# Windowed attention block with adaptive normalisation, then a convolution block

A Trainium2 kernel in Tile, and a series of changes to it. Each change is traced through the code, then its result is given.

The kernel normalises and modulates the tokens, then runs 16 attention heads in 4 key groups over 8 query blocks each; a query block sees its own and its neighbouring key blocks plus two context blocks. For every step `scores` fills PSUM and forms the softmax, `transposes` copies the turned probabilities into 128-column blocks of `pthi` and `ptlo` as high and low parts, and once per half head `pv` multiplies them by the values, gates the result and stores it in the DRAM tile `ozd`. Projection matmuls for later heads are generators in `fillq`, advanced a few matmuls at a time by `fill`; near the end `early_proj` advances the output projection `proj_attn` in the same way. Most working buffers come from page pools in which every page is a tag with one slot. Reads and writes are ordered by dependences tracked in the order of the code, so a load waits only for stores that the code issues before it.

## The inputs

The reference program's inputs, by name, type and shape:

~~~text
x: float32 [1, 1024, 1024]
c: float32 [1, 1024]
ctx: float32 [1, 256, 1024]
c_ctx: float32 [1024]
ada_w: float32 [2, 1024, 3072]
ada_b: float32 [2, 3072]
norm_g: float32 [2, 1024]
attn_w_in: float32 [1, 1024, 5120]
attn_sink: float32 [1, 16]
attn_w_out: float32 [1, 2048, 1024]
conv_w_in: float32 [1, 1024, 6144]
conv_b_in: float32 [1, 6144]
conv_dw_w: float32 [1, 31, 2048]
conv_dw_b: float32 [1, 2048]
conv_ln_g: float32 [1, 2048]
conv_ln_b: float32 [1, 2048]
conv_w_out: float32 [1, 2048, 1024]
final_g: float32 [1024]
~~~

## The kernel

This version passes the check below. Parts that the changes do not touch are left out, as marked.

~~~python
from contextlib import ExitStack
from collections import deque
import numpy as np
import concourse.bass as bass
import concourse.tile as tile
from concourse import mybir
from concourse._compat import with_exitstack
F32 = mybir.dt.float32
F32R = mybir.dt.float32r
AF = mybir.ActivationFunctionType
ALU = mybir.AluOpType
P = 128
D = 1024
T = 1024
CT = 256
KT = D // P
NH = 16
NG = 4
HD = 128
AW = NH * HD
KW = NG * HD
CW = 2 * D
NJ = CW // P
TAPS = 31
EPS = 1e-6
SCALE = HD ** -0.5
NEG = -1.0e30
TB = T // P
ADA_FP = ()
FILL = 12
DEFER = 6
EARLY = 2
FIRST = 5
EARLY_ROWS = 7
EARLY_FROM = 3
KEEP = 8
BYBLOCK = 3
ZV = (1, 4, 7)
P_COST = 1.5
D_COST = 0.75
JSPLIT = 15
ZFROM = 8
EA = 2
LOWS = 5
LATE_FROM = 7
LN_AT = (1, 6, 7)
LN1_AT = ((0, 2), (1, 0), (1, 1))
class Pages:
    def __init__(self, pool, n, tag, words):
        self.pool, self.tag, self.words = pool, tag, words
        self.free_ = deque(range(n))
        self.at = {}
        self.count = 0
    def alloc(self, dt, shape=None, name="pg"):
        if not self.free_:
            raise RuntimeError(str([t[1].name for t in self.at.values()]))
        i = self.free_.popleft()
        self.count += 1
        t = self.pool.tile([P] + list(shape or [self.words]), dt, tag=f"{self.tag}{i}",
                           name=f"{name}_{self.tag}_{self.count}", bufs=1)
        self.at[id(t)] = (i, t)
        return t
    def free(self, *ts):
        for t in ts:
            i, _ = self.at.pop(id(t))
            self.free_.append(i)
class InOrder:
    def __init__(self, tc, eng):
        self.tc, self.eng, self.on = tc, eng, False
    def __getattr__(self, name):
        f = getattr(self.eng, name)
        def call(*a, **k):
            r = f(*a, **k)
            return self.tc.keep_in_program_order(r) if self.on else r
        return call
# ... lines 76 to 83 left out
):
    nc = tc.nc
    V, A, G, PE, SY = (InOrder(tc, e) for e in (nc.vector, nc.scalar, nc.gpsimd, nc.tensor, nc.sync))
    def pin(which):
        for k, e in zip("VAGPS", (V, A, G, PE, SY)):
            e.on = k in which
    PSUM = bass.MemoryType.PSUM
    cpool = ctx_stack.enter_context(tc.tile_pool(name="cpool", bufs=1))
    pgpool = ctx_stack.enter_context(tc.tile_pool(name="pages", bufs=1))
    hfpool = ctx_stack.enter_context(tc.tile_pool(name="halves", bufs=1))
    ps = ctx_stack.enter_context(tc.tile_pool(name="ps", bufs=2, space=PSUM))
    dr = ctx_stack.enter_context(tc.tile_pool(name="dr", bufs=1, space=bass.MemoryType.DRAM))
# ... lines 96 to 98 left out
    def nm(s):
        uid[0] += 1
        return f"{s}_{uid[0]}"
    def ps_s():
        return ps.tile([P, 1024], F32, tag="s", name=nm("pss"), bufs=2)
    oflip = [0]
    def ps_o(i=None):
        if i is None:
            oflip[0] ^= 1
            i = oflip[0]
        return ps.tile([P, 512], F32, tag=f"o{i}", name=nm("pso"), bufs=1)
    def ps_g():
        return ps.tile([P, 512], F32, tag="g", name=nm("psg"), bufs=2)
    flip = [0]
    def ps_og():
        flip[0] ^= 1
        return ps_o() if flip[0] else ps_g()
    def ctile(shape, dt, name):
        return cpool.tile(shape, dt, tag=name, name=name, bufs=1)
    def small(shape, dt=F32, name="sm", bufs=2):
        return cpool.tile(shape, dt, tag=f"{name}", name=nm(name), bufs=bufs)
    def act(out, in_, func, **kw):
        return A.activation(out=out, in_=in_, func=func, **kw)
    def tt(eng, out, a, b, op):
        return eng.tensor_tensor(out=out, in0=a, in1=b, op=op)
    def stt(out, in0, scalar, in1, op0, op1):
        return V.scalar_tensor_tensor(out=out, in0=in0, scalar=scalar, in1=in1, op0=op0, op1=op1)
    def split_lo(eng, lo, full, hi):
        return tt(eng, lo, full, hi.bitcast(F32), ALU.subtract)
    idsel = ctile([P, P + 2], F32, "ident")
# ... lines 129 to 140 left out
    G.memset(ones, 1.0)
    def rstd_of(ssum, n, width, part=None):
        return rstd_end(rstd_root(ssum, n, width, part), width)
    def rstd_root(ssum, n, width, part=None):
        ms = small([P, width], name=f"ms{width}")
        if part is None:
# ... lines 147 to 162 left out
    def mm3(o, wh, wl, rh, rl, start, stop):
        PE.matmul(o, wh, rh, start=start, stop=False)
        PE.matmul(o, wh, rl, start=False, stop=False)
        PE.matmul(o, wl, rh, start=False, stop=stop)
    class WStream:
        def __init__(self, srcs, nraw=2, lo_eng=None, hp=False):
            self.hp = hp
            self.srcs = srcs
            self.raw, self.hl = {}, {}
            self.nl = self.ns = 0
            self.nraw = nraw
            self.lo_eng = lo_eng or (lambda i: V)
# ... lines 175 to 204 left out
        def need(self, i):
            while self.ns <= i:
                self.load()
                self.split()
            return self.hl[i]
        def done(self, i):
            pg.free(*self.hl.pop(i))
    def wcol(c0):
        return k_win[c0 // P]
    wk = [wcol(AW + g * P) for g in range(NG)]
    wv = [wcol(AW + KW + g * P) for g in range(NG)]
    chunks = []
    cidx = {}
    def add_chunk(key, src):
        cidx[key] = len(chunks)
        chunks.append(src)
    for key, src in (("k", 0), wk[0]), (("q", 0), wcol(0)), (("v", 0), wv[0]):
        add_chunk(key, src)
    for h in range(NH):
        add_chunk(("z", h), wcol(AW + 2 * KW + h * P))
        if h + 1 < NH:
            add_chunk(("q", h + 1), wcol((h + 1) * P))
        if h % 4 == 3 and h + 1 < NH:
            add_chunk(("k", h // 4 + 1), wk[h // 4 + 1])
            add_chunk(("v", h // 4 + 1), wv[h // 4 + 1])
    wsA = WStream(chunks, nraw=4, lo_eng=lambda i: V if i < 4 else G)
    R = {}
    araw = {}
    def ada_load(kt):
        if kt % 2 == 0:
            R[kt // 2] = hp.alloc(F32, None, "arow")
        araw[kt] = [pg.alloc(F32, [4, 256], "araw") for _ in range(2)]
        for i in range(2):
            SY.dma_start(out=araw[kt][i], in_=k_ada[kt, i])
    def load_rows(src, n):
        ts = [pg.alloc(F32, [1024], "x") for _ in range(n)]
        for i in range(n):
            SY.dma_start(out=ts[i], in_=src[i * P:(i + 1) * P, :])
        return ts
    zer_pg = hp.alloc(F32, None, "zer")
    zer_r = pg.alloc(F32R, [1024], "zerr")
    zer = zer_pg[:, 0:512]
    G.memset(zer, 0.0)
    V.tensor_copy(zer_r[:, 0:512], zer)
    idle = ps_s()[:, 0:512]
    def spin(n):
        for _ in range(n):
            PE.matmul(idle, zer_r[:, 0:P], zer_r[:, 0:512], start=True, stop=True)
# ... lines 253 to 263 left out
    tp = ps_g()
    PE.transpose(tp[:, 0:48], crow, ident[0:48, 0:48])
    act(cs, tp[:, 0:16], AF.Silu)
    V.tensor_copy(vt[:, 96:112], tp[:, 16:32])
    bcol = ctile([P, 16], F32, "bcol")
    V.tensor_copy(bcol[:, 0:8], tp[:, 32:40])
    V.tensor_scalar(out=bcol[:, 8:16], in0=tp[:, 40:48], scalar1=1.0, scalar2=None, op0=ALU.add)
    hp.free(crow_pg)
    xs1 = load_rows(x[0, 512:1024], 4)
    ada_load(6)
    ada_load(7)
    cx = load_rows(ctx[0], 2)
    vec_pg = pg.alloc(F32, [P], "vecs")
    SY.dma_start(out=vec_pg, in_=k_vecs)
    xt1 = [pg.alloc(F32, [2, 512], "xt") for _ in range(4)]
    for i in range(4):
        SY.dma_start(out=xt1[i], in_=k_xt[i])
    act(small([P, 1], name="warm", bufs=1), cs[:, 0:1], AF.Sqrt, scale=0.0)
    for t in (pthi, ptlo):
        for b in (0, 21):
            V.tensor_copy(t[:, b], zer[:, 0:P])
    c32 = pg.alloc(F32, [KT, 32], "c32")
    csv = cs.rearrange("p (r k) -> p k r", r=2)
    G.memset(c32, 0.0)
    V.tensor_copy(c32[:, :, 0:2], csv)
    hp.free(zer_pg)
    def square(t, ss, eng):
        junk = pg.alloc(F32, [1024], "junk")
        if eng is A:
            act(junk, t, AF.Square, accum_out=ss)
        else:
            V.tensor_tensor_reduce(out=junk, in0=t, in1=t, scale=1.0, scalar=0.0, op0=ALU.mult, op1=ALU.add,
                                   accum_out=ss)
        pg.free(junk)
    def sums(ts, engs):
        ss = small([P, len(ts)], name=f"ssx{len(ts)}", bufs=2)
        for i, eng in enumerate(engs):
            square(ts[i], ss[:, i:i + 1], eng)
        return ss
    def scale_rows(ts, r, engs):
        for i, eng in enumerate(engs):
            if eng is A:
                act(ts[i], ts[i], AF.Copy, scale=r[:, i:i + 1])
            else:
                eng.tensor_scalar(out=ts[i], in0=ts[i], scalar1=r[:, i:i + 1], scalar2=1.0, op0=ALU.mult, op1=ALU.mult)
# ... lines 309 to 311 left out
    def modulated(psrc, dsts, s, b, n, lo_eng, twice=False):
        f = pg.alloc(F32, [1024], "hf")
        if twice is True:
            act(dsts[0][0], psrc, AF.Identity, scale=s, bias=b)
        if twice == "A":
            act(f[:, 0:n], psrc, AF.Identity, scale=s, bias=b)
        else:
            V.tensor_scalar(out=f[:, 0:n], in0=psrc, scalar1=s, scalar2=b, op0=ALU.mult, op1=ALU.add)
        for dh, dl, view in dsts:
            if twice is not True:
                act(dh, view(f), AF.Copy)
            split_lo(lo_eng, dl, view(f), dh)
        pg.free(f)
    def ada_mm(kt):
        o = ps_o(0)[:, 0:256]
        for i in range(2):
            for k in range(4):
                PE.matmul(o[32 * k:32 * k + 32], c32[:, 4 * i + k, :], araw[kt][i][:, k], start=i == 0, stop=i == 1,
                          tile_position=(0, 32 * k))
        pg.free(*araw.pop(kt))
        if kt == KT - 1:
            pg.free(c32)
        return o
    def ada_row(kt):
        o = ada_mm(kt)
        V.tensor_copy(R[kt // 2][:, kt % 2 * 256:kt % 2 * 256 + 256], o)
    def ada_cols(kt):
        rw, m = R[kt // 2], mods[kt]
        cps = ps_o(1)
        for j in range(2):
            c0 = kt % 2 * 256 + j * P
            PE.matmul(cps[:, 2 * j:2 * j + 2], rw[:, c0:c0 + P], sel, start=True, stop=True)
        if kt % 2:
            hp.free(R.pop(kt // 2))
        with tc.high_priority():
            V.tensor_scalar(out=m[:, 0], in0=cps[:, 0:2], scalar1=bcol[:, kt:kt + 1], scalar2=None, op0=ALU.add)
            V.tensor_scalar(out=m[:, 1], in0=cps[:, 2:4], scalar1=bcol[:, 8 + kt:9 + kt], scalar2=vt[:, 96 + kt:97 + kt],
                            op0=ALU.add, op1=ALU.mult)
    def turn(ts, kt, bank):
        tp = bank()
        for i in range(len(ts)):
            PE.transpose(tp[:, i * P:(i + 1) * P], ts[i][:, kt * P:(kt + 1) * P], ident)
        return tp
    def turn_scaled(kt, done=0, between=None):
# ... lines 356 to 365 left out
    def x_tile(tp, kt, half, eng):
        Hh.append(pg.alloc(F32R, [1024], "hh"))
        Hl.append(pg.alloc(F32R, [1024], "hl"))
        sl = slice(half * 512, half * 512 + 512)
        m = mods[kt]
        with tc.high_priority():
            modulated(tp, [(Hh[kt][:, sl], Hl[kt][:, sl], lambda f: f[:, 0:512])], m[:, 1, 0:1], m[:, 0, 0:1], 512, eng, True)
    xf1 = {}
    def x_f(kt):
        xf1[kt] = f = pg.alloc(F32, [1024], "hf")
        stt(f[:, 0:512], xt1[kt // 2][:, kt % 2], mods[kt][:, 1, 0:1], rb1, ALU.mult, ALU.mult)
        if kt % 2:
            pg.free(xt1[kt // 2])
    def x_h(kt):
        act(Hh[kt][:, 512:1024], xf1[kt][:, 0:512], AF.Identity, bias=mods[kt][:, 0, 0:1])
    def x_l(kt):
        stt(Hl[kt][:, 512:1024], xf1[kt][:, 0:512], mods[kt][:, 0, 0:1], Hh[kt][:, 512:1024].bitcast(F32), ALU.add,
            ALU.subtract)
        pg.free(xf1.pop(kt))
# ... lines 385 to 392 left out
    def x_mm(kt, half, acc, which, parts=range(3)):
        sl = slice(half * 512, half * 512 + 512)
        for n in which:
            w = wsA.hl[n]
            for p in parts:
                PE.matmul(acc[n], w[p // 2][:, kt], (Hl if p == 1 else Hh)[kt][:, sl],
                          start=kt == 0 and p == 0, stop=kt == KT - 1 and p == 2)
    def turn_vecs():
        tp = ps_o()
        PE.transpose(tp[:, 0:P], vec_pg, ident)
        V.tensor_copy(vt[:, 0:96], tp[:, 0:96])
        V.tensor_copy(abt, tp[:, 96:P])
        pg.free(vec_pg)
# ... lines 406 to 439 left out
    def second():
        scale_rows(xs0[2:4], r0[:, 2:4], (A, A))
        ada_row(2)
# ... lines 443 to 455 left out
    for kt in range(2, KT):
# ... lines 457 to 466 left out
        if nx < KT:
            ada_cols(nx)
            if kt == 5:
                r1 = rstd_end(root1, 4)
            x_tile(tp, nx, 0, V)
        else:
# ... lines 473 to 483 left out
        if kt == 5:
            rps = ps_o(1)
            for b in range(4):
                PE.matmul(rps[:, b * P:b * P + P], r1[:, b:b + 1].to_broadcast([P, P]), ident, start=True, stop=True)
            rb_pg = hp.alloc(F32, None, "rb")
            rb1 = rb_pg[:, 0:512]
            act(rb1, rps, AF.Copy)
            for i in range(2):
                square(cx[i], ssc[:, i:i + 1], A)
# ... lines 493 to 500 left out
    def vt_split(vf, n, dh, dl):
        tp = ps_o(*vbank)
        for i in range(n // P):
            PE.transpose(tp[:, i * P:(i + 1) * P], vf[:, i * P:(i + 1) * P], ident)
        t3 = tp[:, 0:n].rearrange("p (a b) -> p a b", b=P)
        act(dh, t3, AF.Copy)
        split_lo(V, dl, t3, dh)
    mask_pg = pg.alloc(F32, [1024], "mask")
    mask = mask_pg[:, 0:768]
    SY.dma_start(out=mask[:, 0:640], in_=k_mask)
    SY.dma_start(out=sink, in_=attn_sink.partition_broadcast(P).rearrange("p o h -> p (o h)"))
    V.tensor_scalar(out=nsink, in0=sink, scalar1=-1.0, scalar2=None, op0=ALU.mult)
    ozd = dr.tile([NH, P, T], F32, tag="ozd", name="ozd")
    gd = [dr.tile([1, D], F32, tag=f"gd{i}", name=f"gd{i}") for i in range(2)]
    mod1 = ctile([P, 16], F32, "mod1")
    acc_a = mask_pg[:, 768:1024]
    ada_raw = [cpool.tile([P, n], F32, tag=t, name=t + "_raw", bufs=1)[:, 0:256]
               for t, n in (("dww", NJ * TAPS), ("wsum", NJ * 16))]
    anchor = []
    anchor_p = []
    anchor_a = []
    def after(ins, anchor=anchor):
        if anchor:
            tc.add_manual_dep(ins.ins, anchor[0].ins.name, mybir.DependencyInfo(
                mybir.DependencyClass.NoSync, mybir.DependencyReason.DATA), reason="behind the softmax")
    def ada_rest():
        todo = [(l, c0) for l, c0 in [(0, 2048 + 256 * i) for i in range(4)] + [(1, 256 * i) for i in range(12)]]
        todo = [(l, c0, kt) for l, c0 in todo for kt in range(KT)]
        def load(i):
            l, c0, kt = todo[i]
            SY.dma_start(out=ada_raw[i % 2], in_=ada_w[l, kt * P:(kt + 1) * P, c0:c0 + 256])
        load(0)
        bank = ps_o(1)
        acc, o = bank[:, 0:256], bank[:, 256:512]
        for i, (l, c0, kt) in enumerate(todo):
            if i + 1 < len(todo):
                load(i + 1)
            raw = ada_raw[i % 2]
            if kt == 0:
                after(V.tensor_scalar(out=acc, in0=raw, scalar1=cs[:, kt:kt + 1], scalar2=None, op0=ALU.mult))
                for b in range(2):
                    col = (c0 - 2048 if l == 0 else 1024 + c0) // P + b
                    bs = slice(b * P, b * P + P)
                    stt(acc[:, bs], ident, abt[:, col:col + 1], acc[:, bs], ALU.mult, ALU.add)
            else:
                after(stt(acc, raw, cs[:, kt:kt + 1], acc, ALU.mult, ALU.add))
            yield
            if kt < KT - 1:
# ... lines 549 to 564 left out
    NK = NJ // 2
    wolA, wolC = (dr.tile([2, NK, P, 2, 512], F32, tag=n, name=n) for n in ("wolA", "wolC"))
    def pair_rows(ap, m, kk):
        return ap[kk * 256:kk * 256 + 256, m * 512:m * 512 + 512].rearrange("(a p) n -> p a n", p=P)
    made = []
    def store():
        while made:
            dst, raw = made.pop()
            SY.dma_start(out=dst, in_=raw)
            pg.free(raw)
    def low_parts():
# ... lines 576 to 578 left out
        def load(i):
            if i < len(items):
                raws[i] = pg.alloc(F32, [2, 512], "low")
                SY.dma_start(out=raws[i], in_=items[i][0])
        for i, (_, dst) in enumerate(items):
            load(i)
            raw = raws.pop(i)
            store()
            yield "open"
            for b in range(2):
                after(act(his[:, b], raw[:, b], AF.Copy), anchor_a)
                after(split_lo(G, raw[:, b], raw[:, b], his[:, b]), anchor_p)
                if b == 0:
                    yield "open"
# ... lines 593 to 599 left out
    def proj_attn():
        st, oz = {}, {}
        todo = {"load": 0, "split": 0}
        def load(i):
# ... lines 604 to 609 left out
            if m == 0:
                f = pg.alloc(F32, [2, 512], "ozf")
                SY.dma_start(out=f, in_=ozd[2 * kk:2 * kk + 2, :, h * 512:h * 512 + 512].rearrange("a p n -> p a n"))
                oz[(h, kk)] = f
        def split(i):
            s, kk = seqB[i]
            h, m = subs[s]
            w, wl = st[i]
            wh = pg.alloc(F32R, [2, 512], "woh")
            act(wh, w, AF.Copy)
            pg.free(w)
            st[i] = (wh, wl)
            if m == 0:
                f = oz[(h, kk)]
                oh, ol = pg.alloc(F32R, [2, 512], "ozh"), pg.alloc(F32R, [2, 512], "ozl")
                act(oh, f, AF.Copy)
                split_lo(V, ol, f, oh)
                pg.free(f)
                oz[(h, kk)] = (oh, ol)
        def ahead(i, nl, ns):
            while todo["load"] <= min(i + nl, len(seqB) - 1):
                load(todo["load"])
                todo["load"] += 1
            while todo["split"] <= min(i + ns, len(seqB) - 1):
                split(todo["split"])
                todo["split"] += 1
        def block(s, kk, b, acc, w, o):
            for e in range(2):
                lh, ll = (t[:, e, b * P:b * P + P] for t in o)
                for a, c in ((lh, w[0]), (lh, w[1]), (ll, w[0])):
                    PE.matmul(acc, a, c[:, e], start=kk == 0 and e == 0 and a is lh and c is w[0],
                              stop=kk == NK - 1 and e == 1 and a is ll)
                    yield
        for i in range(EA):
            ahead(i, 0, -1)
            yield
        ahead(0, 1, 0)
        yield
        banks = {4: ps_g(), 5: ps_g()}
        for i in range(EARLY_ROWS):
            ahead(i, EA, min(1, EARLY_ROWS - 1 - i))
            for b in range(2):
                yield from block(0, i, b, banks[4 + b], st[i], oz[(0, i)])
        yield "early"
        ta, tb = ps_s(), ps_s()
        for i in range(4):
            banks[i] = (ta, tb)[i // 2][:, i % 2 * 512:i % 2 * 512 + 512]
        held = []
        xr = None
        for i, (s, kk) in enumerate(seqB):
            h, m = subs[s]
            acc = [banks[b] for b in ((4, 5, 0, 1), (2, 3, 4, 5), (0, 1, 4, 5), (2, 0, 3, 1))[s]]
            ahead(i, EA, 0)
            if kk == 4:
                xr = [pg.alloc(F32, [2, 512], "xr") for _ in range(2)]
                for b in range(4):
                    SY.dma_start(out=xr[b // 2][:, b % 2],
                                 in_=x[0, (4 * h + b) * P:(4 * h + b + 1) * P, m * 512:m * 512 + 512])
            w, o = st.pop(i), oz[(h, kk)]
            if i >= len(seqB) - BYBLOCK:
                ahead(i, EA, 1)
                held.append((kk, w, o))
                bgA(s, kk)
# ... lines 673 to 679 left out
                continue
            for b in range(2 if i < EARLY_ROWS else 0, 4):
                run(block(s, kk, b, acc[b], w, o))
                if b == 2:
                    ahead(i, EA, 1)
            pg.free(*w)
            if m:
                pg.free(*oz.pop((h, kk)))
            bgA(s, kk)
            if kk == NK - 1:
# ... lines 690 to 692 left out
    def evac0(s, b, acc, xr):
        h, m = subs[s]
        ns = slice(m * 512, m * 512 + 512)
        rows = slice((4 * h + b) * P, (4 * h + b + 1) * P)
        if b % 2 == 0:
            x1[(m, b // 2)] = pg.alloc(F32, [2, 512], "x1")
        if m == 0:
            x1[b] = small([P, 2], name="ssf", bufs=8)
        t, ss = x1[(m, b // 2)][:, b % 2], x1[b]
        tt(V, t, acc, gbc0[0][:, ns], ALU.mult)
        tt(G if b % 2 and s < len(subs) - 1 else V, t, t, xr[b // 2][:, b % 2], ALU.add)
        if b % 2:
            pg.free(xr[b // 2])
# ... lines 706 to 739 left out
    x1d = dr.tile([T, D], F32, tag="x1d", name="x1d")
# ... lines 741 to 743 left out
    def early_proj():
        pg.free(*Hh, *Hl, cos, sin)
        for v in projA:
            if v == "early":
                break
            yield
    kvt = {}
    qt = {}
    zt = {}
    def gemm_half(wc, half, o):
        wh, wl = wc
        sl = slice(half * 512, half * 512 + 512)
        for kt in range(KT):
            PE.matmul(o, wh[:, kt], Hh[kt][:, sl], start=kt == 0, stop=False)
            yield
            PE.matmul(o, wh[:, kt], Hl[kt][:, sl], start=False, stop=False)
            yield
            PE.matmul(o, wl[:, kt], Hh[kt][:, sl], start=False, stop=kt == KT - 1)
            yield
    def rope(o, sl, d, ropes=None, hold=None):
        qe, qs = (hp.alloc(F32, None, "rope") for _ in range(2))
        m = (hp if ropes is None else pg).alloc(F32, None, "rope")
        e, w, r = qe[:, 0:512], qs[:, 0:512], m[:, 0:512]
        act(e, o, AF.Copy)
        queue = A if ropes is None else SY
        queue.dma_start(out=w[0:64], in_=e[64:128])
        queue.dma_start(out=w[64:128], in_=e[0:64])
        first = tt(V, r, o, cos[:, sl], ALU.mult)
        tt(G, w, w, sin[:, sl], ALU.mult)
        def add(behind=None):
            i = tt(G if ropes is None and hold is None else V, r, r, w, ALU.add)
            if behind:
                after(i, [behind])
            act(d[0][:, sl], r, AF.Copy)
        def low():
            split_lo(G if ropes is None else V, d[1][:, sl], r, d[0][:, sl])
            hp.free(qe, qs)
            (hp if ropes is None else pg).free(m)
        def rest(behind):
            add(behind)
            low()
        if hold is not None:
            while hold:
                hold.pop()(first)
            hold.append(rest)
        elif ropes is None:
            add()
            low()
        else:
            ropes.extend((add, low))
    vlate = {}
    def finish(kind, n, half, o, d, ropes=None, hold=None):
        sl = slice(half * 512, half * 512 + 512)
        if kind in "kv" and half == 2:
            c = kvt[n][2]
            if kind == "k":
                act(c[:, 0], o[:, 0:CT], AF.Copy)
                i = split_lo(V, c[:, 1], o[:, 0:CT], c[:, 0])
                while hold:
                    hold.pop()(i)
                return None
        if kind in "qk":
            return rope(o, sl, d, ropes, hold)
        if kind == "z":
            act(d[:, sl], o, AF.Tanh, scale=0.5)
            stt(d[:, sl], d[:, sl], 1.0, o, ALU.add, ALU.mult)
            return None
        w = CT if half == 2 else 512
        f = hp.alloc(F32, None, "vf")
        act(f[:, 0:w], o[:, 0:w], AF.Copy)
        def tail():
            if half == 2:
                vt_split(f, CT, *(c[:, i].rearrange("p (a b) -> p a b", b=P) for i in (2, 3)))
            else:
                vt_split(f, 512, *(t[:, half * 4:half * 4 + 4] for t in d))
            hp.free(f)
        return tail
    def target(kind, n):
        if kind == "q":
            qt[n] = d = (pg.alloc(F32R, [1024], "qh"), pg.alloc(F32R, [1024], "ql"))
        elif kind == "k":
            kvt[n] = [pg.alloc(F32R, [1024], "kh"), pg.alloc(F32R, [1024], "kl"), pg.alloc(F32R, [4, CT], "kvc")]
            d = kvt[n][0:2]
        elif kind == "v":
            kvt[n] += [pg.alloc(F32R, [TB, P], "vh"), pg.alloc(F32R, [TB, P], "vl")]
            d = kvt[n][3:5]
        else:
            zt[n] = d = pg.alloc(F32, [1024], "zs")
        return d
    def gemm_ctx(wc, o):
        for kt in range(KT):
            h, l = (t[:, kt % 4] for t in Hc[kt // 4])
            for a, b in ((0, h), (0, l), (1, h)):
                PE.matmul(o[:, 0:CT], wc[a][:, kt], b, start=kt == 0 and a == 0 and b is h, stop=kt == KT - 1 and a == 1)
                yield
    PARTS = {"q": (0, 1), "z": (0, 1), "k": (0, 1, 2), "v": (2, 0, 1)}
    def job(key):
        kind, n = key
        i = cidx[key]
        wc = wsA.need(i)
        d = target(kind, n)
        wsA.load()
        late = None
        hold = [] if kind == "k" else None
        for half in PARTS[kind]:
            o = ps_g()
            gh = gemm_ctx(wc, o) if half == 2 else gemm_half(wc, half, o)
            for m, _ in enumerate(gh):
                yield
                if m == DEFER - 1 and late:
                    late()
            if half == PARTS[kind][0] and wsA.ns <= i + 1:
                wsA.split()
                wsA.load()
            late = finish(kind, n, half, o, d, hold=hold)
        if late:
            vlate[n] = late
        wsA.done(i)
        if key == ("v", NG - 1):
            for t in Hc:
                pg.free(*t)
    def run(gen):
        for _ in gen:
            pass
    fillq = deque()
    finished = set()
    def fill(n, until=None):
        while n > 0 and fillq and until not in finished:
            try:
                next(fillq[0][1])
                n -= 1
            except StopIteration:
                finished.add(fillq.popleft()[0])
    def enqueue(key):
        fillq.append((key, job(key)))
    ptile = {}
    def scores(h, qb):
        g = h // 4
        q = qt[h]
        kk = kvt[g]
        c = kk[2]
        k0, k1 = max(qb - 1, 0), min(qb + 1, TB - 1)
        nw = (k1 - k0 + 1) * P
        s = ps_s()
        w0 = 512 - nw
        qsl = slice(qb * P, qb * P + P)
        ksl = slice(k0 * P, k0 * P + nw)
        for n, (a, b) in enumerate(((0, 0), (0, 1), (1, 0))):
            PE.matmul(s[:, w0:512], q[a][:, qsl], kk[b][:, ksl], start=n == 0, stop=n == 2)
            PE.matmul(s[:, 512:768], q[a][:, qsl], c[:, b], start=n == 0, stop=n == 2)
        p = pg.alloc(F32, [1024], "p")
        sc8 = small([P, 3], name="sc", bufs=6)
        nmx, l0, ri = (sc8[:, i:i + 1] for i in range(3))
        w = nw + CT
        act(p[:, w:w + 1], nsink[:, h:h + 1], AF.Copy)
        sc = dict(scale=-SCALE, scalar=nsink[:, h:h + 1], op0=ALU.add, op1=ALU.min, accum_out=nmx)
        if qb == TB - 1:
            V.tensor_tensor_reduce(
                out=p[:, 0:w].rearrange("p (a b) -> p a b", a=2),
                in0=s[:, w0:768].rearrange("p (a b) -> p a b", a=2),
                in1=mask.rearrange("p (a b) -> p a b", a=2)[:, :, 0:256],
                **sc)
        else:
            V.tensor_tensor_reduce(out=p[:, 0:w], in0=s[:, w0:768], in1=mask[:, 640 - w:640], **sc)
        act(p[:, 0:w + 1], p[:, 0:w + 1], AF.Exp, bias=nmx, scale=-1.0, accum_out=l0)
        V.reciprocal(ri, l0)
        anchor_p[:] = [G.tensor_scalar(out=p[:, 0:w], in0=p[:, 0:w], scalar1=ri, scalar2=1.0, op0=ALU.mult, op1=ALU.mult)]
        ptile[(h, qb)] = p
    def transposes(h, qb):
        p = ptile.pop((h, qb))
        k0, k1 = max(qb - 1, 0), min(qb + 1, TB - 1)
        nb = k1 - k0 + 1
        tb = ps_s()
        ql = qb % 4
        rels = []
        for kb in range(k1, k0 - 1, -1):
            rel = 1 - (kb - qb)
            rels.append(rel)
            PE.transpose(tb[:, rel * P:(rel + 1) * P], p[:, (kb - k0) * P:(kb - k0 + 1) * P], ident)
        for i in range(2):
            PE.transpose(tb[:, (3 + i) * P:(4 + i) * P], p[:, (nb + i) * P:(nb + i + 1) * P], ident)
        pg.free(p)
        tv = tb[:, 0:640].rearrange("p (a b) -> p a b", b=P)
        for r0, r1 in (((0, 2), (3, 5)) if qb == 0 else ((1, 5),) if qb == TB - 1 else ((0, 5),)):
            b0 = 1 + ql + 4 * r0
            bs = slice(b0, b0 + 4 * (r1 - r0 - 1) + 1, 4)
            anchor_a[:] = [act(pthi[:, bs], tv[:, r0:r1], AF.Copy)]
            anchor[:] = [split_lo(V, ptlo[:, bs], tv[:, r0:r1], pthi[:, bs])]
    def pv(h, half):
        g = h // 4
        c, vh, vl = kvt[g][2:5]
        o = ps_o(0)
        q0 = half * 4
        work = [(*(c[:, n, i * P:i * P + P] for n in (2, 3)), slice(13 + 4 * i, 17 + 4 * i), slice(0, 512)) for i in range(2)]
        for kb in range(max(q0 - 1, 0), min(q0 + 4, TB - 1) + 1):
            qa, qz = max(kb - 1, q0), min(kb + 1, q0 + 3)
            b0 = 1 + 4 * (1 - (kb - qa)) + (qa - q0)
            n = qz - qa + 1
            if n == 1 and kb > qa:
                work.append((vh[:, kb], vl[:, kb], slice(0, 5, 4), slice(256, 512)))
            elif n == 1:
                work.append((vh[:, kb], vl[:, kb], slice(9, 22, 12), slice(0, 256)))
            else:
                work.append((vh[:, kb], vl[:, kb], slice(b0, b0 + 5 * (n - 1) + 1, 5),
                             slice((qa - q0) * P, (qz - q0 + 1) * P)))
        for n, (a, b, ps_, os_) in enumerate(work):
            last = n == len(work) - 1
            PE.matmul(o[:, os_], a, pthi[:, ps_], start=n == 0, stop=False)
            PE.matmul(o[:, os_], a, ptlo[:, ps_], start=False, stop=False)
            PE.matmul(o[:, os_], b, pthi[:, ps_], start=False, stop=last)
        sl = slice(half * 512, half * 512 + 512)
        oz = hp.alloc(F32, None, "oz")
        stt(oz[:, 0:512], o, 0.5, zt[h][:, sl], ALU.mult, ALU.mult)
        SY.dma_start(out=ozd[h, :, sl], in_=oz[:, 0:512])
        hp.free(oz)
        if half:
            pg.free(zt.pop(h))
            pg.free(*qt.pop(h))
    d0 = [target("k", 0), [], []]
    tails = []
    ropes0 = deque()
    def finished0(half, acc, which=range(3), ropes=None):
        for n in which:
            t = finish("kqv"[n], 0, half, acc[n], d0[n], ropes)
            if t:
                tails.append(t)
    def ctx0(kind, n, bank=ps_g):
        o = bank()
        for _ in gemm_ctx(wsA.hl[n], o):
            pass
        t = finish(kind, 0, 2, o, d0[n])
        if t:
            tails.append(t)
# ... lines 977 to 983 left out
    for kt in range(KT):
# ... lines 985 to 996 left out
        if 0 < kt < 5:
            for _ in range(2):
                b = (KT - len(ctodo)) % 3
                c_tile(ctodo.popleft(), lambda: ps_o(b) if b < 2 else ps_g())
        if kt == 5:
            for i in (1, 2):
                d0[i].extend(target("kqv"[i], 0))
            wsA.load()
        if kt >= 6 and tails:
            tails.pop(0)()
        if kt == 6:
            wsA.split()
            ctx0("k", 0)
        if kt == 7:
            ctx0("v", 2, lambda: ps_o(1))
        if kt == KT - 1:
            scores(0, 0)
# ... lines 1014 to 1019 left out
    while len(tails) > 1:
        tails.pop(0)()
    steps = [(h, qb) for h in range(NH) for qb in range(TB)]
    lows = low_parts()
    lstate = ["shut"]
    pvq = deque()
    vbank.append(0)
    enqueue(("z", 0))
    enqueue(("q", 1))
    fill(18)
    while tails:
        tails.pop()()
    for _ in range(2):
        next(adag)
    for i, (h, qb) in enumerate(steps):
        if qb == 0:
            for n in (() if h % 4 == 3 else (h + 1,) if h % 4 or not h else (h, h + 1)):
                enqueue(("z", n))
                if n + 1 < NH:
                    enqueue(("q", n + 1))
        if (h, qb) == (NH - 1, EARLY_FROM - 2):
            run(lows)
        if h == NH - 1 and EARLY_FROM - 2 <= qb < EARLY_FROM:
            next(projA)
        if (h, qb) == (NH - 1, EARLY_FROM):
            next(projA)
            fillq.append((("wo", 0), early_proj()))
        nxt = steps[i + 1] if i + 1 < len(steps) else None
        regroup = nxt and nxt[1] == 0 and nxt[0] % 4 == 0
        if nxt and nxt[1] == 0:
            fill(1000, ("q", h + 1))
        if nxt and not regroup:
            scores(*nxt)
        if not regroup:
            fill(15 if h and h % 4 == 0 and qb < 4 else FILL)
        if pvq:
            pv(*pvq.popleft())
        if regroup:
            g = nxt[0] // 4
            old = kvt[g - 1]
            run(job(("k", g)))
            transposes(h, qb)
            run(job(("v", g)))
            pv(h, 1)
            pg.free(*old)
            scores(*nxt)
            vlate.pop(g)()
            continue
        transposes(h, qb)
        if lstate[0] == "open" or h and (h % 4 < 3 or qb < LOWS):
            lstate[0] = next(lows, "shut")
        else:
            store()
        if qb % 4 == 3:
            pvq.append((h, qb // 4))
        for _ in range(2 if qb == 1 or qb == 6 and h % 2 else 1):
            if next(adag, None):
                break
    while pvq:
        fill(12)
        pv(*pvq.popleft())
    fill(1000)
    pg.free(*kvt[NG - 1])
    pg.free(mask_pg)
    def gate_rows(i):
        t = pg.alloc(F32, [1024], "gate")
        SY.dma_start(out=t, in_=gd[i].partition_broadcast(P).rearrange("p o d -> p (o d)"))
        return t
    for _ in adag:
        pass
    stt(mod1[:, 8:16], mod1[:, 8:16], 1.0, vt[:, 104:112], ALU.add, ALU.mult)
    gbc0.append(gate_rows(0))
    dwr = pg.alloc(F32, [1024], "dwr"), pg.alloc(F32, [1024], "dwr")
    for i in range(2):
        G.memset(dwr[i][0:32, :], 0.0)
        SY.dma_start(out=dwr[i][0:TAPS, :], in_=conv_dw_w[0, :, i * 1024:(i + 1) * 1024])
    def turn_taps(q):
        o = ps_o()
        for i in range(4):
            j = q * 4 + i
            PE.transpose(o[:, i * 32:(i + 1) * 32], dwr[j // 8][0:32, (j % 8) * P:(j % 8 + 1) * P], ident[0:32, 0:32])
        V.tensor_copy(dww[:, q * 4:q * 4 + 4, :], o[:, 0:128].rearrange("p (a b) -> p a b", b=32)[:, :, 0:TAPS])
        if q == 3:
# ... lines 1103 to 1117 left out
    zsd = dr.tile([NJ, P, T], F32, tag="zsd", name="zsd")
    ubuf, usbuf = [], []
    for t in ("pthi", "ptlo"):
        f = cpool.tile([P, 5, 528], F32, tag=t, name=nm("ubuf"), bufs=1)
# ... lines 1122 to 1127 left out
    def sum_taps():
        V.tensor_copy(wsum[:, :, 0:1], dww[:, :, 0:1])
        tt(V, wsum[:, :, 1:16], dww[:, :, 2:31:2], dww[:, :, 1:30:2], ALU.add)
    dwb2 = ctile([P, NJ], F32, "dwb2")
    V.tensor_scalar(out=dwb2, in0=vt[:, 48:64], scalar1=2.0, scalar2=None, op0=ALU.mult)
# ... lines 1133 to 1137 left out
    def v2(ap):
        return ap.rearrange("p (a b) -> p a b", b=256)
    def conv_dve(j, n0, n1):
        u, st = ubuf[j % 4], conv[(j, n0)]
        n = n1 - n0
        if n0 == 256:
            acc = ps_o(0)
            e, sm = acc[:, 0:n], acc[:, 256:256 + n]
        else:
# ... lines 1147 to 1153 left out
        def chain(ins):
            nonlocal last
            if last is not None:
                tc.add_manual_dep(ins.ins, last.ins.name, mybir.DependencyInfo(
                    mybir.DependencyClass.NoSync, mybir.DependencyReason.DATA), reason="interleave")
            last = ins
# ... lines 1160 to 1233 left out
    def advance(dt):
        pump(pq, "p", dt, P_COST)
        pump(dq, "d", dt, D_COST)
    def vh(j, half):
        return vpg[j][:, :, half * 256:half * 256 + 256]
    def layer_norm(half):
# ... lines 1240 to 1290 left out
    def late_seq():
        yield from layer_norm(0)
        for j in range(JSPLIT, NJ):
            conv_unit(j, 256, 512)
        while dq or pq:
            advance(2.6)
            yield 2.6
        yield from layer_norm(1)
# ... lines 1299 to 1367 left out
        def __missing__(self, key):
            return sigp[:, key[1]]
# ... lines 1370 to 1386 left out
    def tok_rows(ap, h, b):
        n0 = h * 256 + b % 2 * P
        return ap.rearrange("(n a) d -> a n d", a=2)[b // 2, n0:n0 + P]
    def w_load(i):
        s, kk = seqB[i]
        m = subs[s][1]
        w, wl = pg.alloc(F32, [2, 512], "wo"), pg.alloc(F32R, [2, 512], "wol")
        SY.dma_start(out=w, in_=pair_rows(Wp, m, kk))
        SY.dma_start(out=wl.bitcast(F32), in_=wolC[m, kk])
        wst[i] = [w, wl]
    def w_split(i):
        w, wl = wst[i]
        wh = pg.alloc(F32R, [2, 512], "woh")
        act(wh, w, AF.Copy)
        pg.free(w)
        wst[i] = (wh, wl)
# ... lines 1403 to 1410 left out
    def vdone(k, h):
        if h:
            pg.free(vpg.pop(k))
# ... lines 1414 to 1472 left out
    def bgB(s, kk):
        ln_run(14.0, (s, kk) in LN1_AT)
    def proj_out():
        todo = {"load": 0, "split": 0, "g": 0}
        def ahead(i, nl, ns, ng):
            while todo["load"] <= min(i + nl, len(seqB) - 1):
                w_load(todo["load"])
                todo["load"] += 1
            while todo["split"] <= min(i + ns, len(seqB) - 1):
                w_split(todo["split"])
                todo["split"] += 1
            while todo["g"] <= min(i + ng, len(seqB) - 1):
                s, kk = seqB[todo["g"]]
                for e in range(2):
                    g_split(s, 2 * kk + e)
                todo["g"] += 1
# ... lines 1489 to 1495 left out
        for i, (s, kk) in enumerate(seqB):
# ... lines 1497 to 1502 left out
            gh = [gst[(h, 2 * kk + e)] for e in range(2)]
            def block(b, cols=slice(0, 512), o=None, first=False, kk=kk, wh=wh, wl=wl, gh=gh, acc=acc):
                bs = slice(b % 2 * P, b % 2 * P + P)
                o = acc[b] if o is None else o
                for e in range(2):
                    lh, ll = gh[e][:, 0, b // 2, bs], gh[e][:, 1, b // 2, bs]
                    PE.matmul(o, lh, wh[:, e, cols], start=(kk == 0 or first) and e == 0, stop=False)
                    PE.matmul(o, lh, wl[:, e, cols], start=False, stop=False)
                    PE.matmul(o, ll, wh[:, e, cols], start=False, stop=kk == NK - 1 and e == 1)
# ... lines 1512 to 1606 left out
def _columns(w):
    return w.reshape(KT, P, -1, P).transpose(2, 1, 0, 3)
def _laid_out(i):
    rows = [i["c"], i["c_ctx"], i["norm_g"], i["ada_b"][0, 0:2 * D]]
    vecs = [i["conv_b_in"], i["conv_dw_b"], i["conv_ln_g"], i["conv_ln_b"], i["ada_b"][0, 2 * D:], i["ada_b"][1]]
    ada = i["ada_w"][0, :, 0:2 * D].reshape(2, 4, P, 2, KT, P).transpose(4, 0, 2, 1, 3, 5).reshape(KT, 2, P, 4, 2 * P)
    return {"k_rows": np.concatenate([v.reshape(-1, P) for v in rows]),
            "k_vecs": np.concatenate([v.reshape(-1, P) for v in vecs]),
            "k_ada": ada, "k_win": _columns(i["attn_w_in"][0]), "k_wconv": _columns(i["conv_w_in"][0]),
            "k_xt": i["x"][0, 512:].reshape(512, 4, 2, P).transpose(1, 3, 2, 0)}
_INS = ["x", "ctx", "ada_w", "attn_sink", "attn_w_out", "conv_dw_w", "conv_w_out", "final_g"]
_OUTS = [((1, T, D), "float32")]
def kernel(**inputs):
# ... lines 1620 to 1625 left out
    for name, a in named:
        arrays[f"in_{name}_dram"] = np.ascontiguousarray(a)
        args.append(nc.dram_tensor(f"in_{name}_dram", a.shape, mybir.dt.from_np(a.dtype), kind="ExternalInput").ap())
    for i, (shape, dtype) in enumerate(_OUTS):
        dt = mybir.dt.from_np(np.dtype(dtype))
        args.append(nc.dram_tensor(f"out_{i}_dram", shape, dt, kind="ExternalOutput").ap())
# ... lines 1632 to 1636 left out
~~~

## The check

Each version is built for the chip and then run in the instruction-level simulator with its race detector on. The run must end, and the outputs must be finite and agree with the reference within bounds. A version can fail by a data race (a PSUM bank conflict among them), a semaphore race, a deadlock, NaN or inf, wrong values, a read of memory that it has not written, or a refusal by the build. The simulator fills memory that was never written with NaN and refuses most reads of bytes that still belong to an earlier tile. Tile gives a tile its slot at its first write; tiles of one tag take their slots in the order in which the code first writes them, while other ready work may be reordered; a deadlock over slots is found when the kernel is built.

## Change 1, to the kernel above

~~~diff
--- before.py
+++ after.py
@@ -647,7 +647,7 @@
         yield
         banks = {4: ps_g(), 5: ps_g()}
         for i in range(EARLY_ROWS):
-            ahead(i, EA, min(1, EARLY_ROWS - 1 - i))
+            ahead(i, min(EA, EARLY_ROWS - 1 - i), min(1, EARLY_ROWS - 1 - i))
             for b in range(2):
                 yield from block(0, i, b, banks[4 + b], st[i], oz[(0, i)])
         yield "early"
@@ -909,56 +909,84 @@
         V.reciprocal(ri, l0)
         anchor_p[:] = [G.tensor_scalar(out=p[:, 0:w], in0=p[:, 0:w], scalar1=ri, scalar2=1.0, op0=ALU.mult, op1=ALU.mult)]
         ptile[(h, qb)] = p
+        if qb == TB - 1:
+            pg.free(*qt.pop(h))
     def transposes(h, qb):
         p = ptile.pop((h, qb))
         k0, k1 = max(qb - 1, 0), min(qb + 1, TB - 1)
         nb = k1 - k0 + 1
         tb = ps_s()
         ql = qb % 4
-        rels = []
         for kb in range(k1, k0 - 1, -1):
-            rel = 1 - (kb - qb)
-            rels.append(rel)
-            PE.transpose(tb[:, rel * P:(rel + 1) * P], p[:, (kb - k0) * P:(kb - k0 + 1) * P], ident)
+            at = 2 - 2 * (kb - qb)
+            PE.transpose(tb[:, at * P:(at + 1) * P], p[:, (kb - k0) * P:(kb - k0 + 1) * P], ident)
         for i in range(2):
-            PE.transpose(tb[:, (3 + i) * P:(4 + i) * P], p[:, (nb + i) * P:(nb + i + 1) * P], ident)
+            at = 1 + 2 * i
+            PE.transpose(tb[:, at * P:(at + 1) * P], p[:, (nb + i) * P:(nb + i + 1) * P], ident)
         pg.free(p)
         tv = tb[:, 0:640].rearrange("p (a b) -> p a b", b=P)
-        for r0, r1 in (((0, 2), (3, 5)) if qb == 0 else ((1, 5),) if qb == TB - 1 else ((0, 5),)):
-            b0 = 1 + ql + 4 * r0
-            bs = slice(b0, b0 + 4 * (r1 - r0 - 1) + 1, 4)
+        a0, a1 = int(qb == TB - 1), 4 if qb == 0 else 5
+        runs = [(a0, a1, slice(ql + 4 * a0, ql + 4 * a1 - 3, 4))]
+        if h % 2 == 0 and qb == 3:
+            runs = [(1, 5, slice(7, 20, 4)), (0, 1, slice(20, 21))]
+        elif h % 2 == 0 and qb == 4:
+            runs = [(0, 4, slice(0, 13, 4)), (4, 5, slice(21, 22))]
+        for r0, r1, bs in runs:
             anchor_a[:] = [act(pthi[:, bs], tv[:, r0:r1], AF.Copy)]
+        for r0, r1, bs in runs:
             anchor[:] = [split_lo(V, ptlo[:, bs], tv[:, r0:r1], pthi[:, bs])]
-    def pv(h, half):
-        g = h // 4
-        c, vh, vl = kvt[g][2:5]
-        o = ps_o(0)
-        q0 = half * 4
-        work = [(*(c[:, n, i * P:i * P + P] for n in (2, 3)), slice(13 + 4 * i, 17 + 4 * i), slice(0, 512)) for i in range(2)]
-        for kb in range(max(q0 - 1, 0), min(q0 + 4, TB - 1) + 1):
-            qa, qz = max(kb - 1, q0), min(kb + 1, q0 + 3)
-            b0 = 1 + 4 * (1 - (kb - qa)) + (qa - q0)
-            n = qz - qa + 1
-            if n == 1 and kb > qa:
-                work.append((vh[:, kb], vl[:, kb], slice(0, 5, 4), slice(256, 512)))
-            elif n == 1:
-                work.append((vh[:, kb], vl[:, kb], slice(9, 22, 12), slice(0, 256)))
-            else:
-                work.append((vh[:, kb], vl[:, kb], slice(b0, b0 + 5 * (n - 1) + 1, 5),
-                             slice((qa - q0) * P, (qz - q0 + 1) * P)))
+    shared = []
+    def pv_mm(o, work):
         for n, (a, b, ps_, os_) in enumerate(work):
             last = n == len(work) - 1
             PE.matmul(o[:, os_], a, pthi[:, ps_], start=n == 0, stop=False)
             PE.matmul(o[:, os_], a, ptlo[:, ps_], start=False, stop=False)
             PE.matmul(o[:, os_], b, pthi[:, ps_], start=False, stop=last)
+    def pv(h, half):
+        if half == 2:
+            return pv_shared(h)
+        c, vh, vl = kvt[h // 4][2:5]
+        o = ps_o(0)
+        q0 = half * 4
+        work = [(*(c[:, n, i * P:i * P + P] for n in (2, 3)), slice(4 + 8 * i, 8 + 8 * i), slice(0, 512)) for i in range(2)]
+        for kb in range(q0, q0 + 4):
+            qa, qz = max(kb - 1, q0), min(kb + 1, q0 + 3)
+            b0 = qa - q0 + 8 * (qa - kb + 1)
+            work.append((vh[:, kb], vl[:, kb], slice(b0, b0 + 9 * (qz - qa) + 1, 9), slice((qa - q0) * P, (qz - q0 + 1) * P)))
+        pv_mm(o, work)
         sl = slice(half * 512, half * 512 + 512)
+        if h % 2 == 0 and half == 0:
+            shared[:] = [pg.alloc(F32, [1024], "ozs")]
+        part = shared[0]
         oz = hp.alloc(F32, None, "oz")
-        stt(oz[:, 0:512], o, 0.5, zt[h][:, sl], ALU.mult, ALU.mult)
-        SY.dma_start(out=ozd[h, :, sl], in_=oz[:, 0:512])
+        own, edge = (slice(128, 512), slice(0, 128)) if half else (slice(0, 384), slice(384, 512))
+        zv = zt[h][:, sl]
+        e0 = 256 * half + 128 * (1 - h % 2)
+        stt(part[:, e0:e0 + 128], o[:, edge], 0.5, zv[:, edge], ALU.mult, ALU.mult)
+        stt(oz[:, own], o[:, own], 0.5, zv[:, own], ALU.mult, ALU.mult)
+        SY.dma_start(out=ozd[h, :, sl][:, own], in_=oz[:, own])
         hp.free(oz)
         if half:
+            act(part[:, 768 - 256 * (h % 2):1024 - 256 * (h % 2)], zt[h][:, 384:640], AF.Copy)
             pg.free(zt.pop(h))
-            pg.free(*qt.pop(h))
+    def pv_shared(h):
+        vh, vl = kvt[h // 4][3:5]
+        o = ps_o(0)
+        pv_mm(o[:, 0:256], [(vh[:, 4], vl[:, 4], slice(3, 21, 17), slice(0, 256))])
+        pv_mm(o[:, 256:512], [(vh[:, 3], vl[:, 3], slice(16, 22, 5), slice(0, 256))])
+        part = shared.pop()
+        oz = hp.alloc(F32, None, "oz")
+        ov, sv, pv_ = (t[:, 0:512].rearrange("p (q e n) -> p e q n", q=2, e=2) for t in (o, oz, part))
+        zv = part[:, 512:1024].rearrange("p (e q n) -> p e q n", q=2, e=2)
+        for e in range(2):
+            stt(sv[:, e], ov[:, e], 0.5, zv[:, e], ALU.mult, ALU.mult)
+        tt(V, oz[:, 0:512], oz[:, 0:512], part[:, 0:512], ALU.add)
+        for e in range(2):
+            SY.dma_start(out=ozd[h - e, :, 384:640].rearrange("p (q n) -> p q n", q=2), in_=sv[:, e])
+        hp.free(oz)
+        pg.free(part)
+        if h % 4 == 3:
+            pg.free(vh, vl)
     d0 = [target("k", 0), [], []]
     tails = []
     ropes0 = deque()
@@ -1061,7 +1089,7 @@
             transposes(h, qb)
             run(job(("v", g)))
             pv(h, 1)
-            pg.free(*old)
+            pg.free(*old[:3])
             scores(*nxt)
             vlate.pop(g)()
             continue
@@ -1072,14 +1100,17 @@
             store()
         if qb % 4 == 3:
             pvq.append((h, qb // 4))
+        if qb == 1 and h and h % 2 == 0:
+            pvq.append((h - 1, 2))
         for _ in range(2 if qb == 1 or qb == 6 and h % 2 else 1):
             if next(adag, None):
                 break
     while pvq:
         fill(12)
         pv(*pvq.popleft())
+    pv(NH - 1, 2)
     fill(1000)
-    pg.free(*kvt[NG - 1])
+    pg.free(*kvt[NG - 1][:3])
     pg.free(mask_pg)
     def gate_rows(i):
         t = pg.alloc(F32, [1024], "gate")
~~~

The change re-lays pthi and ptlo, moves the key blocks that straddle the halves into a pv_shared call per head pair, frees qt earlier, and shortens the early load lookahead. Two things are to be checked: whether slots 3, 16, 20 and 21 keep both heads' blocks until pv_shared reads them, and whether every load of ozd columns 384:640 follows the pv_shared stores to them.

`transposes` puts the next, own and previous key in blocks 0, 2 and 4 of `tb` and the context in 1 and 3; block a goes to slot ql + 4a. An odd head writes slot 3 at qb 3 and slot 16 at qb 4; an even head sends those two blocks to 20 and 21. Slot 3 would otherwise be a = 0 at qb 7, skipped by `a0`, and slot 16 a = 4 at qb 0, skipped by `a1`. For odd h below 15, `pv_shared(h)` is queued at (h + 1, 1) and popped at (h + 1, 2), before `transposes(h + 1, 3)` rewrites slot 20. All four blocks survive.

Pairs up to heads 12 and 13 are stored by step (14, 2); `projA` first loads at (15, 1). Heads 14 and 15 are stored by `pv(NH - 1, 2)` and loaded as row 7. The early loop loads at most to i + min(EA, 6 - i), never past 6. It reaches "early" after 7 × 12 = 84 yields, and at most 5 × 12 + 12 = 72 precede that call. Row 7's load therefore follows the stores.

Verdict: it passes the check.

Result: the version passed the check.

## Change 2, on top of change 1

~~~diff
--- before.py
+++ after.py
@@ -279,9 +279,6 @@
     for i in range(4):
         SY.dma_start(out=xt1[i], in_=k_xt[i])
     act(small([P, 1], name="warm", bufs=1), cs[:, 0:1], AF.Sqrt, scale=0.0)
-    for t in (pthi, ptlo):
-        for b in (0, 21):
-            V.tensor_copy(t[:, b], zer[:, 0:P])
     c32 = pg.alloc(F32, [KT, 32], "c32")
     csv = cs.rearrange("p (r k) -> p k r", r=2)
     G.memset(c32, 0.0)
@@ -519,6 +516,7 @@
     anchor = []
     anchor_p = []
     anchor_a = []
+    anchor_z = []
     def after(ins, anchor=anchor):
         if anchor:
             tc.add_manual_dep(ins.ins, anchor[0].ins.name, mybir.DependencyInfo(
@@ -622,8 +620,8 @@
             if m == 0:
                 f = oz[(h, kk)]
                 oh, ol = pg.alloc(F32R, [2, 512], "ozh"), pg.alloc(F32R, [2, 512], "ozl")
-                act(oh, f, AF.Copy)
-                split_lo(V, ol, f, oh)
+                after(act(oh, f, AF.Copy), anchor_z[0:1] if i else [])
+                after(split_lo(V, ol, f, oh), anchor_z[1:2] if i else [])
                 pg.free(f)
                 oz[(h, kk)] = (oh, ol)
         def ahead(i, nl, ns):
@@ -805,8 +803,7 @@
         if kind in "qk":
             return rope(o, sl, d, ropes, hold)
         if kind == "z":
-            act(d[:, sl], o, AF.Tanh, scale=0.5)
-            stt(d[:, sl], d[:, sl], 1.0, o, ALU.add, ALU.mult)
+            anchor_z[:] = [act(d[:, sl], o, AF.Tanh, scale=0.5), stt(d[:, sl], d[:, sl], 1.0, o, ALU.add, ALU.mult)]
             return None
         w = CT if half == 2 else 512
         f = hp.alloc(F32, None, "vf")
@@ -962,8 +959,8 @@
         own, edge = (slice(128, 512), slice(0, 128)) if half else (slice(0, 384), slice(384, 512))
         zv = zt[h][:, sl]
         e0 = 256 * half + 128 * (1 - h % 2)
-        stt(part[:, e0:e0 + 128], o[:, edge], 0.5, zv[:, edge], ALU.mult, ALU.mult)
-        stt(oz[:, own], o[:, own], 0.5, zv[:, own], ALU.mult, ALU.mult)
+        stt(oz[:, 0:512], o, 0.5, zv, ALU.mult, ALU.mult)
+        V.tensor_copy(part[:, e0:e0 + 128], oz[:, edge])
         SY.dma_start(out=ozd[h, :, sl][:, own], in_=oz[:, own])
         hp.free(oz)
         if half:
@@ -1108,6 +1105,7 @@
     while pvq:
         fill(12)
         pv(*pvq.popleft())
+    fill(12)
     pv(NH - 1, 2)
     fill(1000)
     pg.free(*kvt[NG - 1][:3])
~~~

The change drops the zero fill of pthi and ptlo, computes each full half into oz before copying its edge, orders the oz splits behind anchor_z, and adds a fill(12) before the last pv call. Two things are to be checked: whether every slot that pv_mm reads has been written by transposes, and whether early_proj, advanced by fill(12), loads only ozd rows already stored.

`pv` reads context slots 4 to 7 and 12 to 15, then 8, 17; 0, 9, 18; 1, 10, 19; and 2, 11. Head 0 writes 0, 4, 8, 12 at qb 0; 1, 5, 9, 13, 17 at qb 1; 2, 6, 10, 14, 18 at qb 2; and 7, 11, 15, 19, 20 at qb 3. `pv(0, 0)` is popped at (0, 4), so all its slots are written. `pv_shared(1)` adds 21 from head 0 and 3 and 16 from head 1, written at qb 4, 3 and 4.

An early row is 12 yields. `early_proj` joins `fillq` at (15, 3), so five steps, one `while pvq` pass and the new `fill(12)` spend at most 84 and end inside row 6. The cap keeps loads at row 6, heads 12 and 13, whose shared store came at (14, 2). Row 7 lies beyond "early".

The full `stt` fills `oz` before `V.tensor_copy` takes `edge`, giving `part` the same values. Each `anchor_z` edge points to an instruction traced earlier, and the pages are freed in the code before they are taken again, so it closes no circle.

Verdict: it passes the check.

Result: the version passed the check.

## Change 3, on top of change 1

~~~diff
--- before.py
+++ after.py
@@ -1108,9 +1108,8 @@
     while pvq:
         fill(12)
         pv(*pvq.popleft())
-    pv(NH - 1, 2)
     fill(1000)
-    pg.free(*kvt[NG - 1][:3])
+    pg.free(*kvt[NG - 1])
     pg.free(mask_pg)
     def gate_rows(i):
         t = pg.alloc(F32, [1024], "gate")
~~~

The change removes the final pv(NH - 1, 2) call and frees all five entries of kvt[NG - 1] instead of the first three. Two things are to be checked: whether columns 384:640 of ozd for the last two heads are written before proj_attn loads them, and whether the vh, vl and ozs pages are each released exactly once where later allocations need them.

`pv` stores only `own`: columns 0:384 for half 0 and 640:1024 for half 1. Columns 384:640 are stored by `pv_shared`. The step loop queues `(h - 1, 2)` at qb 1 of h = 2, 4, ..., 14, which makes seven calls, the last for heads 12 and 13. The eighth, for heads 14 and 15, was the deleted line.

`proj_attn` reaches row 7 in its second loop, where `ahead(i, EA, 0)` at i = 5 loads `ozd[2 * kk:2 * kk + 2, :, h * 512:h * 512 + 512]` with kk 7. That is heads 14 and 15, columns 0:512, of which 384:512 still hold the simulator's NaN fill. For those columns the load has no store to wait for, and on a chip it would fetch leftover bytes.

`vh` and `vl` of the last group are now freed once, by `pg.free(*kvt[NG - 1])`. The `ozs` page taken by `pv(14, 0)` is a second fault: its `pg.free(part)` sits in the skipped `pv_shared`, so it stays held. A held page changes no value; the unwritten columns break the load of row 7.

Verdict: it produces NaN or inf.

Result: the version produced NaN or inf.

~~~text
NonfiniteError: ozd_602 has 32768 nan elements, 25%
~~~

## Change 4, on top of change 1

~~~diff
--- before.py
+++ after.py
@@ -279,9 +279,6 @@
     for i in range(4):
         SY.dma_start(out=xt1[i], in_=k_xt[i])
     act(small([P, 1], name="warm", bufs=1), cs[:, 0:1], AF.Sqrt, scale=0.0)
-    for t in (pthi, ptlo):
-        for b in (0, 21):
-            V.tensor_copy(t[:, b], zer[:, 0:P])
     c32 = pg.alloc(F32, [KT, 32], "c32")
     csv = cs.rearrange("p (r k) -> p k r", r=2)
     G.memset(c32, 0.0)
@@ -943,9 +940,9 @@
             PE.matmul(o[:, os_], a, ptlo[:, ps_], start=False, stop=False)
             PE.matmul(o[:, os_], b, pthi[:, ps_], start=False, stop=last)
     def pv(h, half):
+        c, vh, vl = kvt[h // 4][2:5]
         if half == 2:
-            return pv_shared(h)
-        c, vh, vl = kvt[h // 4][2:5]
+            return pv_shared(h, vh, vl)
         o = ps_o(0)
         q0 = half * 4
         work = [(*(c[:, n, i * P:i * P + P] for n in (2, 3)), slice(4 + 8 * i, 8 + 8 * i), slice(0, 512)) for i in range(2)]
@@ -969,8 +966,7 @@
         if half:
             act(part[:, 768 - 256 * (h % 2):1024 - 256 * (h % 2)], zt[h][:, 384:640], AF.Copy)
             pg.free(zt.pop(h))
-    def pv_shared(h):
-        vh, vl = kvt[h // 4][3:5]
+    def pv_shared(h, vh, vl):
         o = ps_o(0)
         pv_mm(o[:, 0:256], [(vh[:, 4], vl[:, 4], slice(3, 21, 17), slice(0, 256))])
         pv_mm(o[:, 256:512], [(vh[:, 3], vl[:, 3], slice(16, 22, 5), slice(0, 256))])
@@ -985,8 +981,6 @@
             SY.dma_start(out=ozd[h - e, :, 384:640].rearrange("p (q n) -> p q n", q=2), in_=sv[:, e])
         hp.free(oz)
         pg.free(part)
-        if h % 4 == 3:
-            pg.free(vh, vl)
     d0 = [target("k", 0), [], []]
     tails = []
     ropes0 = deque()
@@ -1089,7 +1083,8 @@
             transposes(h, qb)
             run(job(("v", g)))
             pv(h, 1)
-            pg.free(*old[:3])
+            pv(h, 2)
+            pg.free(*old)
             scores(*nxt)
             vlate.pop(g)()
             continue
@@ -1100,7 +1095,7 @@
             store()
         if qb % 4 == 3:
             pvq.append((h, qb // 4))
-        if qb == 1 and h and h % 2 == 0:
+        if qb == 1 and h % 4 == 2:
             pvq.append((h - 1, 2))
         for _ in range(2 if qb == 1 or qb == 6 and h % 2 else 1):
             if next(adag, None):
@@ -1110,7 +1105,7 @@
         pv(*pvq.popleft())
     pv(NH - 1, 2)
     fill(1000)
-    pg.free(*kvt[NG - 1][:3])
+    pg.free(*kvt[NG - 1])
     pg.free(mask_pg)
     def gate_rows(i):
         t = pg.alloc(F32, [1024], "gate")
~~~

The change drops the zero fill, passes vh and vl to pv_shared, runs it inside the regroup branch for the last pair of groups 0 to 2, and frees whole kvt groups there. Two things are to be checked: whether each head pair gets exactly one pv_shared call while its pthi and ptlo slots and vh, vl are live, and whether pv_mm reads only slots that transposes has written.

`qb == 1 and h % 4 == 2` queues odd heads 1, 5, 9 and 13; the regroup branch calls `pv(h, 2)` for 3, 7 and 11; the tail calls it for 15. That is eight calls for eight pairs. A queued call is popped at qb 2, before `transposes` at qb 3 of that even head rewrites slot 20, and its group's pages are freed only later. In the regroup branch `kvt[h // 4]` is `old`; `pv(h, 2)` stands after `pv(h, 1)` has completed `part` and before `pg.free(*old)`. For 15, `pg.free(*kvt[NG - 1])` follows the call. Slots, `vh` and `vl` are live each time, and each page is freed once.

By (0, 3) head 0 has written 0 to 2, 4 to 15 and 17 to 20. `pv` reads 4 to 7 and 12 to 15 for the context, and 8, 17; 0, 9, 18; 1, 10, 19; 2, 11 for the keys, all within that set. `pv_shared` reads 3, 16, 20 and 21, written at qb 3 and 4 of its two heads. The zero fill has no reader.

Verdict: it passes the check.

Result: the version passed the check.

## Change 5, on top of change 1

~~~diff
--- before.py
+++ after.py
@@ -279,9 +279,6 @@
     for i in range(4):
         SY.dma_start(out=xt1[i], in_=k_xt[i])
     act(small([P, 1], name="warm", bufs=1), cs[:, 0:1], AF.Sqrt, scale=0.0)
-    for t in (pthi, ptlo):
-        for b in (0, 21):
-            V.tensor_copy(t[:, b], zer[:, 0:P])
     c32 = pg.alloc(F32, [KT, 32], "c32")
     csv = cs.rearrange("p (r k) -> p k r", r=2)
     G.memset(c32, 0.0)
~~~

The change deletes the start-up copies that write zeros from zer into blocks 0 and 21 of pthi and ptlo. Two things are to be checked: whether transposes writes blocks 0 and 21 before the first pv or pv_shared matmul that reads them, and whether every strided slice given to pv_mm selects only blocks holding the intended head and query block.

Block 0 is ql + 4a with ql = 0 and a = 0, so `transposes(0, 0)` writes it through `slice(0, 13, 4)`. `pv(0, 0)`, the first call of `pv_mm`, is queued at (0, 3) and popped at (0, 4). Block 21 is written by `transposes(0, 4)` through `slice(21, 22)` and read by `pv_shared(1)`, queued at (2, 1) and popped at (2, 2). Both are written before their first read, and both held probabilities, not the zeros, by then.

For query block qa and key block kb, `transposes` stores a = 2 - 2 * (kb - qa) at slot ql + 4a, which is qa - q0 + 8 * (qa - kb + 1), exactly `b0`. The next query raises ql by 1 and a by 2, a step of 9. The key slices are 8, 17; 0, 9, 18; 1, 10, 19; and 2, 11. Context blocks a = 1 and a = 3 are 4 to 7 and 12 to 15. `slice(3, 21, 17)` takes 3 from the odd head and 20 from the even one, both query 3 on key 4; `slice(16, 22, 5)` takes 16 and 21, query 4 on key 3. No slice needs a zero block.

Verdict: it passes the check.

Result: the version passed the check.

## Change 6, on top of change 4

~~~diff
--- before.py
+++ after.py
@@ -644,7 +644,7 @@
         yield
         banks = {4: ps_g(), 5: ps_g()}
         for i in range(EARLY_ROWS):
-            ahead(i, min(EA, EARLY_ROWS - 1 - i), min(1, EARLY_ROWS - 1 - i))
+            ahead(i, EA, min(1, EARLY_ROWS - 1 - i))
             for b in range(2):
                 yield from block(0, i, b, banks[4 + b], st[i], oz[(0, i)])
         yield "early"
~~~

The change restores the load lookahead in the early rows of proj_attn to EA, without the cap at the last early row. Two things are to be checked: whether the ozd load for kk 7 is issued after pv_shared stores columns 384:512 of the last two heads, and whether pg has pages for the extra loads while the last group's kvt pages are held.

A z or q job is 2 × 24 = 48 yields. `fillq` is drained at the regroup of (11, 7). Heads 12, 13 and 14 then spend 108 + 96 + 96, and (15, 0) to (15, 2) spend 36: 336, exactly seven jobs through z 15. `early_proj` therefore receives all 12 units of each step from (15, 3), one row per step, so row 4 falls in (15, 7) and row 5 in `while pvq: fill(12)`.

Row 5 now runs `ahead(5, EA, 1)`, which loads row 7: heads 14 and 15 of `ozd`, columns 0:512. `pv(14, 0)` and `pv(15, 0)` have stored 0:384 only. Columns 384:512 are stored by `pv(NH - 1, 2)`, which stands after that loop. The load comes first in the code, so it waits for no such store and reads the NaN fill. A chip would read leftover bytes.

Pages decide nothing here: `alloc` hands one out or raises, and `scores(15, 7)` has already returned two from `qt`. A page that is granted is filled by the same early DMA.

Verdict: it produces NaN or inf.

Result: the version produced NaN or inf.

~~~text
NonfiniteError: ozd_598 has 32768 nan elements, 25%
~~~

## Change 7, to the kernel above

~~~diff
--- before.py
+++ after.py
@@ -279,9 +279,6 @@
     for i in range(4):
         SY.dma_start(out=xt1[i], in_=k_xt[i])
     act(small([P, 1], name="warm", bufs=1), cs[:, 0:1], AF.Sqrt, scale=0.0)
-    for t in (pthi, ptlo):
-        for b in (0, 21):
-            V.tensor_copy(t[:, b], zer[:, 0:P])
     c32 = pg.alloc(F32, [KT, 32], "c32")
     csv = cs.rearrange("p (r k) -> p k r", r=2)
     G.memset(c32, 0.0)
~~~

The change deletes the start-up copies that write zeros from zer into blocks 0 and 21 of pthi and ptlo. Two things are to be checked: whether the pv slices slice(0, 5, 4) and slice(9, 22, 12) read only blocks that have been written, and whether the 256-column matmuls using them add zero to the query block outside their key's window.

`transposes` starts its slices at `1 + ql + 4 * r0`, and with ql up to 3 and block index up to 4 it covers slots 1 to 20. Slots 0 and 21 were given their contents by the deleted loop. `pv(0, 0)`, popped at (0, 4), takes kb from 0 to 4. At kb = 4, qa and qz are both 3, so n is 1 and kb > qa: the entry is `slice(0, 5, 4)`, slots 0 and 4. Slot 4 was written at qb 3; slot 0 was not. The matmul with `pthi[:, ps_]` is the first of that entry's three, so it reads unwritten bytes of `pthi` before slot 0 of `ptlo` is read.

That matmul writes columns 256:512, queries 2 and 3. Key block 4 lies outside query 2's window, and the zeros in slot 0 made its share vanish. With half 1, kb = 3 takes `slice(9, 22, 12)`, where slot 21 did the same for query 5; that is a second read of the same kind, met later. On a chip, leftover bytes times `vh` would be added to both queries.

Verdict: it reads memory that it has not written, or goes out of bounds.

Result: the version read memory that it had not written, or went out of bounds.

~~~text
RuntimeError: Attempt to read data for sbuf tensor pthi_75 (id: 12) accessed memory that's partially uninitialized
~~~
